# A change to a kernel

A Trainium2 kernel in raw Bass for eight cores. Each change is traced through the code before it is run; then its result is given, and at the end why.

## The inputs

From the reference program:

~~~python
D_MODEL = 1024
BATCH = 1
SEQ = 1024
DEPTH = 1
SSM_EXPAND = 2
SSM_D_INNER = SSM_EXPAND * D_MODEL
SSM_HEAD_DIM = 64
SSM_HEADS = SSM_D_INNER // SSM_HEAD_DIM
SSM_GROUPS = 8
SSM_STATE = 128
SSM_CONV = 4
SSM_CHUNK = 256
SSM_XBC = SSM_D_INNER + 2 * SSM_GROUPS * SSM_STATE
SC_WIDTH = D_MODEL
SC_CONV = 3
D_IN_PROJ = SSM_D_INNER + SSM_XBC + SSM_HEADS + 4 * SC_WIDTH
SPLIT_Z = SSM_D_INNER
SPLIT_XBC = SPLIT_Z + SSM_XBC
SPLIT_DT = SPLIT_XBC + SSM_HEADS
SPLIT_SCB = SPLIT_DT + SC_WIDTH
SPLIT_SCC = SPLIT_SCB + SC_WIDTH
SPLIT_SCX = SPLIT_SCC + SC_WIDTH
N_BRANCH = 2
DN_ALPHA = (2 * DEPTH) ** 0.25
DN_BETA = (8 * DEPTH) ** -0.25
LN_EPS = 1e-5
RMS_EPS = 1e-5
DT_MIN = 1e-3
DT_MAX = 1e-1
kernel_name = "hybrid_ssd_shortconv_gated_merge"
_drawn_inputs = setup_inputs
def setup_inputs(seed: int = 0) -> dict:
    key = jax.random.key(seed)
    ks = jax.random.split(key, 20)
    f32 = jnp.float32
    nrm = lambda k, shape, sc: jax.random.normal(k, shape, f32) * sc
    u_dt = jax.random.uniform(ks[7], (DEPTH, SSM_HEADS), f32)
    dt0 = jnp.exp(u_dt * (math.log(DT_MAX) - math.log(DT_MIN)) + math.log(DT_MIN))
    dt_bias = dt0 + jnp.log(-jnp.expm1(-dt0))
    return {
        "x": nrm(ks[0], (BATCH, SEQ, D_MODEL), 1.0),
        "c": nrm(ks[1], (BATCH, D_MODEL), 1.0),
        "w_mod": nrm(ks[2], (DEPTH, D_MODEL, 3 * D_MODEL), 0.5 * D_MODEL ** -0.5),
        "b_mod": nrm(ks[3], (DEPTH, 3 * D_MODEL), 0.01),
        "w_in": nrm(ks[4], (DEPTH, D_MODEL, D_IN_PROJ), D_MODEL ** -0.5),
        "conv_ssm_w": nrm(ks[5], (DEPTH, SSM_CONV, SSM_XBC), SSM_CONV ** -0.5),
        "conv_ssm_b": nrm(ks[6], (DEPTH, SSM_XBC), 0.01),
        "dt_bias": dt_bias,
        "a_log": jnp.log(jax.random.uniform(ks[8], (DEPTH, SSM_HEADS), f32, 1.0, 16.0)),
        "d_skip": 1.0 + nrm(ks[9], (DEPTH, SSM_HEADS), 0.1),
        "ssm_norm_w": 1.0 + nrm(ks[10], (DEPTH, SSM_D_INNER), 0.1),
        "conv_sc_w": nrm(ks[11], (DEPTH, SC_CONV, SC_WIDTH), SC_CONV ** -0.5),
        "w_branch_a": nrm(ks[12], (DEPTH, SSM_D_INNER, D_MODEL), DN_BETA * SSM_D_INNER ** -0.5),
        "w_branch_b": nrm(ks[13], (DEPTH, SC_WIDTH, D_MODEL), DN_BETA * SC_WIDTH ** -0.5),
        "w_gate": nrm(ks[14], (DEPTH, D_MODEL, N_BRANCH * D_MODEL), D_MODEL ** -0.5),
        "b_gate": nrm(ks[15], (DEPTH, N_BRANCH * D_MODEL), 0.01),
        "w_out": nrm(ks[16], (DEPTH, D_MODEL, D_MODEL), DN_BETA * D_MODEL ** -0.5),
        "ln_g": 1.0 + nrm(ks[17], (DEPTH, D_MODEL), 0.1),
        "ln_b": nrm(ks[18], (DEPTH, D_MODEL), 0.01),
    }
def setup_inputs(seed=0):
    import zlib
    import numpy as np
    out = dict(_drawn_inputs(seed))
    spreads = {}
    factors = {'b_mod': 8.0,
     'conv_ssm_b': 8.0,
     'd_skip': 8.0,
     'ssm_norm_w': 6.386,
     'b_gate': 30.065,
     'ln_b': 5.848}
    for name, (base, spread) in spreads.items():
        noise = np.random.default_rng([zlib.crc32(name.encode()), seed]).standard_normal(out[name].shape)
        drawn = base * np.exp(spread * noise) if base else spread * noise
        out[name] = __import__('jax').numpy.asarray(drawn.astype(out[name].dtype))
    for name, factor in factors.items():
        out[name] = (out[name] * factor).astype(out[name].dtype)
    return out
~~~

## The kernel

This version passes the check below. Parts that the changes do not touch are left out, as marked.

~~~python
import numpy as np
import concourse.bass as bass
from concourse import mybir
F32 = mybir.dt.float32
F32R = mybir.dt.float32r
ALU = mybir.AluOpType
ACT = mybir.ActivationFunctionType
N_CORES = 8
P = 128
SEQ = 1024
D = 1024
KT = D // P
CH = SEQ // P
OWN = SEQ - P
HALF = 512
QUARTER = 256
INNER = 2 * D
GROUPS = 8
GW = INNER // GROUPS
HEADS = 32
HPG = HEADS // GROUPS
HD = INNER // HEADS
HALO = 4
WIN = P + HALO
LN_EPS = 1e-5
RMS_EPS = 1e-5
ALPHA = 2.0 ** 0.25
X_COL = INNER
B_COL = X_COL + INNER
C_COL = B_COL + GROUPS * P
DT_COL = C_COL + GROUPS * P
SCB_COL = DT_COL + HEADS
SCC_COL = SCB_COL + D
SCX_COL = SCC_COL + D
SCG_COL = SCX_COL + D
CONV_W = 0
CONV_B = CONV_W + 4 * 32
SC_W = CONV_B + 32
B_MOD = SC_W + 3 * 8
NORM_W = B_MOD + 16
C_VEC = NORM_W + 16
MASK = C_VEC + 8
N_PAR = MASK + CH
R_DTB, R_ALOG, R_DSKIP, R_GATE = 0, HEADS, 2 * HEADS, 3 * HEADS
R_MOD = R_GATE + 2 * D
R_LNG = R_MOD + D
R_LNB = R_LNG + D
R_C = R_LNB + D
N_ROWS = R_C + D
RAW, RING = 3, 5
TAIL_RAW = 8
TAIL_EARLY = 4
AHEAD = RING - 1
CV = 2
X_BY_SCALAR = 5
MOD_RING = 2
WIN_RING = 3
LO_PARTS = 2
LO_COLS = HALF // LO_PARTS
def schedule():
    own = {
        3: ([("C", 1)], [("SG", 0)]), 4: ([("SCC", 1)], [("SCX", 1)]), 5: ([], [("SB", 0)]),
        6: ([("C", 2)], [("SG", 1)]), 7: ([("SCC", 2), ("WA", 0)], [("WA", 1), ("SCX", 2)]), 8: ([], [("Z", 1)]),
        9: ([("C", 3)], [("SB", 1)]), 10: ([("SCC", 3), ("WA", 2)], [("WA", 3), ("SCX", 3)]), 11: ([], [("GT", 2)]),
        12: ([("C", 4)], []), 13: ([("SCC", 4), ("WA", 4)], [("WA", 5), ("SCX", 4)]), 14: ([], [("Z", 2)]),
        15: ([("C", 5)], []), 16: ([("SCC", 5), ("WA", 6)], [("WA", 7), ("SCX", 5)]), 17: ([], [("GT", 3)]),
        18: ([("C", 6)], [("SCC", 6)]), 19: ([("SCC", 7), ("WA", 8)], [("WA", 9), ("SCX", 6)]), 20: ([], [("Z", 3)]),
        21: ([("WA", 10), ("C", 7)], [("SCX", 7), ("WA", 11)]), 22: ([], [("GT", 1)]),
    }
    gate_mods = {5: (0,), 7: (1,), 8: (2,), 10: (3,), 11: (4,), 13: (5,), 14: (6,), 16: (7,), 17: (8,)}
    between = {16: [("qT", 0)], 19: [("gate", 0)], 22: [("qT", 1)]}
    jobs = [("first", 0), ("lo", ("P", 2, 0)), ("tap", 0), ("tap", 1),
            ("dt", 0), ("conv", 0), ("conv", 1), ("P", 2), ("dtT", 0), ("Q", 2), ("T", 0),
            ("tap", 2), ("C", 0), ("SCC", 0), ("decay", 0), ("hi", ("P", 3, 0)),
            ("conv", 2), ("Z", 0), ("T", 1), ("SCX", 0)]
    for i in range(3, 3 * GROUPS - 1):
        g, r = divmod(i, 3)
        jobs += [("P", i)] + (between.get(i, []) if r else [("A", g - 1)]) + [("Q", i), ("T", i - 1), ("tap", i)]
        jobs += own[i][0] + [("conv", i)] + own[i][1]
        jobs += [("mod", m) for m in gate_mods.get(i, ())] + [(("state", "y", "yT")[r], g - 1)]
        jobs += [("rms", g - 1)] if r == 2 else []
    i, g = 3 * GROUPS - 1, GROUPS - 1
    jobs += [("rms", g - 1), ("P", i), ("yT", g - 1), ("Q", i), ("tap", i), ("hi", ("WA", 2 * g - 1, 0)), ("conv", i),
             ("T", i - 1), ("WA", 2 * g - 2), ("GT", 0), ("T", i), ("WA", 2 * g - 1), ("A", g),
             ("state", g), ("WB", 0), ("y", g), ("WB", 1), ("yT", g), ("rms", g), ("WB", 2), ("WA", 2 * g), ("mix", 0),
             ("WB", 3), ("mT", 0), ("WA", 2 * g + 1), ("mix", 1), ("WO", 0), ("mT", 1), ("WO", 2), ("WO", 1), ("WO", 3)]
    return jobs
WINDOWS = ("C", "SCC", "SCX")
N_UNITS = {"first": 2, "P": 1, "Z": 4, "SG": 4, "SB": 4, "GT": 4,
           "WB": 2, "WA": 1, "WO": 2}
WHOLE = ("WB", "WO")
N_TFILLS = {"dt": 2, "dtT": 1, "decay": 1, "T": 2, "A": 1, "state": 1, "y": 1, "yT": 1, "qT": 1, "mT": 1, "gate": 2}
N_OFILLS = {"C": 1, "SCC": 1, "SCX": 1, "Z": 1, "SG": 1, "SB": 1, "GT": 1, "WB": 1, "WA": 1, "WO": 1}
def numbered():
    unit, tfill, ofill = {}, {}, {}
    n = t = o = 0
    for job in schedule():
        unit[job], tfill[job], ofill[job] = n, t, o
        n += N_UNITS.get(job[0], 0)
        t += N_TFILLS.get(job[0], 0)
        if job[0] in ("WB", "WO") and job[1] % 2:
            ofill[job] = ofill[(job[0], job[1] - 1)]
        else:
            o += N_OFILLS.get(job[0], 0)
    return unit, tfill, ofill, n
def tile_kind(i):
    return divmod(i, 3)
def conv_tile(i):
    g, r = tile_kind(i)
    return 16 + g if r == 0 else 2 * g + r - 1
def build(nc, x, par_in, rows_in, w_mod, w_mod_gate, w_dt, w_units, w_windows, out):
    jobs = schedule()
    unit, tfill, ofill, n_units = numbered()
    vector_units = [unit[(i[0], i[1])] + i[2] for kind, i in jobs if kind == "lo"]
    whole_units = [unit[job] + k for job in jobs if job[0] in WHOLE for k in range(N_UNITS[job[0]])]
    def lo_by_vector(n):
        return n in vector_units
    def slot_before(n):
        return max(m for m in range(n % RING, n, RING) if m not in whole_units)
    def split_count(n):
        return sum(m not in whole_units for m in range(n + 1))
    def lo_value(n):
        return sum(lo_by_vector(m) == lo_by_vector(n) and m not in whole_units for m in range(n + 1))
    top = [1152]
    def place(name, shape, dt=F32, at=None):
        size = (4 * int(np.prod(shape[1:])) + 31) // 32 * 32
        where = top[0] if at is None else at
        if at is None:
            top[0] += size
        return nc.alloc_sbuf_tensor_at(name, shape, dt, offset=where)
    u2 = place("u2", [P, 2, KT, SEQ], F32R)
    u_at = top[0] - 64 * 1024
    w_sc = place("w_sc", [P, 2, KT, D], at=u_at)
    raw = place("raw", [P, RAW, 1024])
    w_hi = place("w_hi", [P, RING, 1024], F32R)
    w_lo = place("w_lo", [P, RING, 1024], F32R)
# ... lines 137 to 144 left out
    xt_at = top[0]
# ... lines 146 to 152 left out
    h_f = place("h_f", [P, KT, P])
# ... lines 154 to 198 left out
    mv = place("mv", [P, CH, 2])
    rstd = place("rstd", [P, CH])
    shift_x = place("shift_x", [P, CH], at=xw_at + 7424)
    sq = place("sq", [P, GROUPS])
    y_rstd = place("y_rstd", [P, GROUPS])
    eps = place("eps", [P, 2])
    std_e = place("std_e", [P, 2])
    stats_e, mv_e, rstd_e = stats[:].rearrange("p a b c -> p (a b) c"), mv[:, 0, :], rstd[:, 0:1]
    assert top[0] <= nc.sbuf_usable_end, (top[0], nc.sbuf_usable_end)
    raw_tail = place("raw_tail", [P, KT, SEQ], at=u_at + 32 * 1024)
    mx = place("mx", [P, D], at=u_at)
    m_f = place("m_f", [P, KT, P], at=u_at + 4096)
    res = place("res", [P, D], at=u_at + 12288)
    ob = place("ob", [P, D], at=u_at + 16384)
    mb = place("mb", [P, D], at=u_at + 24576)
    x_own = place("x_own", [P, D], at=u_at + 8192)
    lng_b = place("lng_b", [P, D], at=u_at + 20480)
    lnb_b = place("lnb_b", [P, D], at=u_at + 28672)
    pair = [nc.alloc_psum_tensor(f"pair{k}", [P, SEQ], F32) for k in range(2)]
    tbs = nc.alloc_psum_tensor("tbs", [P, SEQ], F32)
    tb = [tbs[:, HALF * k:HALF * (k + 1)] for k in range(2)]
    ows = nc.alloc_psum_tensor("ows", [P, SEQ], F32)
    ow = [ows[:, HALF * k:HALF * (k + 1)] for k in range(2)]
    last_columns = tb[tfill[("mT", 0)] % 2][:, 0:QUARTER]
    S = nc.alloc_semaphore
    consts = S("consts")
# ... lines 225 to 232 left out
    used = S("units_multiplied")
    t_filled, t_free = S("t_filled"), [S("t_free0"), S("t_free1")]
# ... lines 235 to 238 left out
    mod_ready, gate_s, b1_s = S("mod_ready"), S("gate_steps"), S("scale_bias_plus_one")
    x_filled, uf_s, um_s, uhi_s = S("x_filled"), S("u_written"), S("u_masked"), S("u_hi")
    ulo_pool, ulo_vec = S("u_lo_by_pool"), S("u_lo_by_vector")
    tap_s, conv_s, silu_s, silu_half_s = S("first_tap"), S("taps_added"), S("tile_ready"), S("last_tile_half_ready")
    dt_sum_s, dts, dta, exp_a_s = S("dt_parts_added"), S("dt_steps"), S("dt_act_steps"), S("exp_a_ready")
    bo_s = S("b_own_copied")
    c_s, c_ready, v_s = S("c_taps"), S("c_ready"), S("v_steps")
    am_s = S("am_ready")
    st_s, m_s, comb_s, sq_s = S("state_copied"), S("m_ready"), S("combine_steps"), S("squared")
    ms_s, y_rstd_s = S("y_mean_square"), S("y_rstd_ready")
    yhi_s = S("y_hi_written")
    tg_s = S("tg_ready")
    bg_in, x_own_in, late_in, last_s = S("gate_block_bias_in"), S("x_own_in"), S("late_in"), S("last_columns")
    mb_s, mx_s, fin_s = S("mix_prepared"), S("mixed"), S("final_steps")
    out_ready, out_s = S("out_weighted"), S("out_stored")
    std_s, root_vec = S("last_root_by_scalar"), S("last_inverse_root")
    GT_ORDER = [i for kind, i in jobs if kind == "GT"]
    win_jobs = [job for job in jobs if job[0] in WINDOWS]
    win_count = win_jobs.index
    tail = unit[("WB", 0)]
    last_branch_bank = pair[0][:, 0:HALF]
    def raw_slot(n):
        m = n - tail
        if m < 0:
            return n % RAW
        turn = m % (RAW + TAIL_RAW)
        if TAIL_EARLY <= turn < TAIL_EARLY + RAW:
            return (tail - RAW + turn - TAIL_EARLY) % RAW
        return RAW + (turn if turn < TAIL_EARLY else turn - RAW)
    def raw_loads(n):
        return sum(raw_slot(m) == raw_slot(n) for m in range(n + 1))
    def raw_unit(n):
        slot = raw_slot(n)
        if slot < RAW:
            return raw[:, slot, :].rearrange("p (j c) -> p j c", j=2)
        h, s = divmod(slot - RAW, TAIL_EARLY)
        return raw_tail[:, 2 * s:2 * s + 2, HALF * h:HALF * (h + 1)]
    def hi_unit(n):
        return w_hi[:, n % RING, :].rearrange("p (j c) -> p j c", j=2)
    def lo_unit(n):
        return w_lo[:, n % RING, :].rearrange("p (j c) -> p j c", j=2)
    def last_unit(job):
        return unit[job] + N_UNITS[job[0]] - 1
    def wait_used(eng, job):
        eng.wait_ge(used, last_unit(job) + 1)
    def wait_window(eng, job):
        eng.wait_ge(win_used, win_count(job) + 1)
    def wait_t(eng, t):
        eng.wait_ge(t_filled, t + 1)
    def wait_t_read(eng, t):
        eng.wait_ge(t_free[t % 2], t // 2 + 1)
    def wait_o_read(eng, o):
        eng.wait_ge(o_free[o % 2], o // 2 + 1)
    def wait_lo(eng, n):
        eng.wait_ge(lo_vec if lo_by_vector(n) else lo_pool, lo_value(n))
    def x_bank(kt):
        return pair[1] if kt == 1 else tbs
    def u_steps(kt, h):
        return 2 * kt + h + 1
    def wait_u_lo(eng, kt):
        eng.wait_ge(ulo_pool, min(kt + 1, KT - 1))
        eng.wait_ge(ulo_vec, kt + 1 if kt < KT - 1 else KT + 1)
    def bg_of(k):
        return bg_last if k == len(GT_ORDER) - 1 else bg_row
    def heads_of(row, g, n=HPG, h0=0):
        return row[:, HPG * g + h0:HPG * g + h0 + n]
    with nc.Block() as block:
        @block.sync
        def _(sp):
            def load_gate_mod(m):
                if m >= MOD_RING:
                    sp.wait_ge(gate_s, m - MOD_RING + 1)
                if m < KT:
                    sp.dma_start(wm[:, m % MOD_RING, :], w_mod_gate[m]).then_inc(mod_in[m % MOD_RING], 16)
                else:
                    sp.dma_start(wm[0:1, m % MOD_RING, :], rows_in[0:1, R_MOD:R_MOD + D]).then_inc(mod_in[m % MOD_RING], 16)
            def load_unit(n):
                if tail <= n < tail + TAIL_EARLY:
                    wait_used(sp, ("P", 3 * GROUPS - 1))
                elif tail + TAIL_EARLY + RAW <= n < tail + RAW + TAIL_RAW:
                    wait_used(sp, ("GT", 0))
                elif n >= RAW:
                    before = n - (RAW + TAIL_RAW if n >= tail + RAW + TAIL_RAW else RAW + TAIL_EARLY if n >= tail else RAW)
                    if before in whole_units:
                        sp.wait_ge(used, before + 1)
                    else:
                        wait_lo(sp, before)
                sp.dma_start(raw_unit(n), w_units[n].rearrange("p (j c) -> p j c", j=2)).then_inc(raw_in[raw_slot(n)], 16)
            def load_x(first, end):
                for c in range(first, end):
                    sp.dma_start(xt[:, c, :], x[P * c:P * (c + 1), :]).then_inc(x_in[c], 16)
            def load_mod(kt):
                for a in range(2):
                    sp.dma_start(w_sc[:, a, kt, :], w_mod[kt, a]).then_inc(sc_in[kt][a], 16)
# ... lines 333 to 344 left out
            def load_window(job):
                k = win_count(job)
                if k >= WIN_RING:
                    sp.wait_ge(win_used, k - WIN_RING + 1)
                sp.dma_start(w_win[:, k % WIN_RING, :], w_windows[k]).then_inc(win_in[k % WIN_RING], 16)
            gt_loaded = [0]
            def load_gate_bias():
                k = gt_loaded[0]
                gt_loaded[0] += 1
                if k == len(GT_ORDER) - 1:
                    sp.wait_ge(gate_s, KT + 1)
                elif k:
                    wait_o_read(sp, ofill[("GT", GT_ORDER[k - 1])])
                sp.dma_start(bg_of(k)[:],
                             rows_in[0:1, R_GATE + HALF * GT_ORDER[k]:R_GATE + HALF * (GT_ORDER[k] + 1)]
                             .partition_broadcast(P).rearrange("p a d -> p (a d)")).then_inc(bg_in, 16)
# ... lines 361 to 389 left out
        def _(act):
            a_ = nc.scalar
            split = [0]
            def split_hi(upto):
                while split[0] <= min(upto, n_units - 1):
                    n = split[0]
                    split[0] += 1
                    if n in whole_units:
                        continue
                    act.wait_ge(raw_in[raw_slot(n)], 16 * raw_loads(n))
                    if n >= RING:
                        act.wait_ge(used, slot_before(n) + 1)
                    a_.copy(hi_unit(n), raw_unit(n)).then_inc(hi_done, 1)
            def normalise(c):
                act.wait_ge(rstd_s, c // (CH // 2) + 1)
                a_.activation(xt[:, c, :], xt[:, c, :], ACT.Identity, bias=shift_x[:, c:c + 1],
                              scale=rstd[:, c:c + 1]).then_inc(xn_act, 1)
# ... lines 407 to 433 left out
            for job in jobs:
                kind, i = job
                t, o = tfill[job], ofill[job]
                decays_follow = kind == "P" and i >= 3 and tile_kind(i)[1] == 0
# ... lines 438 to 448 left out
                elif kind == "tap":
# ... lines 450 to 453 left out
                    if i >= CV:
                        wait_t(act, tfill[("T", i - CV)] + 1)
                        if tile_kind(i - CV)[1] == 0:
                            act.wait_ge(bo_s, tile_kind(i - CV)[0] + 1)
# ... lines 458 to 464 left out
                elif kind == "conv":
                    act.wait_ge(conv_s, 3 * (i + 1))
                    if i < 3 * GROUPS - 1:
                        a_.activation(cv[:, i % CV, :], cv[:, i % CV, :], ACT.Silu).then_inc(silu_s, 1)
                    else:
                        for h in range(2):
# ... lines 471 to 473 left out
                elif kind == "dtT":
                    act.wait_ge(dts, 1)
                    a_.activation(dtv[2][:], dtv[1][:], ACT.Exp, scale=-1.0).then_inc(dta, 1)
                    act.wait_ge(dts, 2)
                    a_.activation(dtv[4][:], dtv[3][:], ACT.Ln).then_inc(dta, 1)
                elif kind == "decay":
                    wait_t(act, t)
                    a_.activation(wdec[:, 0:CH - 1, :].rearrange("p c h -> p (c h)"), tb[t % 2][:, 0:HEADS * (CH - 1)],
                                  ACT.Exp).then_inc(dta, 1)
                    a_.activation(dec_in[:], tb[t % 2][:, 256:256 + HEADS], ACT.Exp).then_inc(t_free[t % 2], 1)
                elif kind == "T" and tile_kind(i)[1] == 0:
                    g = tile_kind(i)[0]
                    act.wait_ge(silu_s, i + 1)
                    if g:
                        wait_t(act, tfill[("state", g - 1)])
                    a_.copy(b_own[:], cv[:, i % CV, OWN:SEQ]).then_inc(bo_s, 1)
                    for k in range(2):
                        n_c = (4, 3)[k]
                        wait_t(act, t + k)
                        a_.copy(bt[:, 4 * k:4 * k + n_c, :],
                                tb[(t + k) % 2][:, 0:P * n_c].rearrange("p (c n) -> p c n", c=n_c)
                                ).then_inc(t_free[(t + k) % 2], 1)
                elif kind == "C":
                    wait_o_read(act, o)
                    a_.activation(c_own[:, i % 2, :], c_own[:, i % 2, :], ACT.Silu).then_inc(c_ready, 1)
                elif kind == "SCC":
                    wait_window(act, job)
                    if i >= 2:
                        act.wait_ge(v_s, 3 * (i - 2) + 1)
                    a_.copy(scc[:, i % 2, :], ow[o % 2][:, 0:WIN]).then_inc(o_free[o % 2], 1)
                elif kind in ("Z", "SG"):
                    dst = (sz if kind == "Z" else q)[:, HALF * i:HALF * (i + 1)]
                    wait_used(act, job)
                    a_.activation(dst, ow[o % 2][:], ACT.Silu).then_inc(o_free[o % 2], 1)
                elif kind == "GT":
                    wait_o_read(act, o)
                    a_.activation(tg[:, HALF * i:HALF * (i + 1)], tz[:], ACT.Tanh, scale=0.5).then_inc(tg_s, 1)
                elif kind == "A":
                    if i:
                        wait_t(act, tfill[("y", i - 1)])
                    wait_t(act, t)
                    a_.activation(e_s[:].rearrange("p h l -> p (h l)"), tb[t % 2][:], ACT.Exp
                                  ).then_inc(t_free[t % 2], 1)
                    split_hi(unit[job] - 1 + AHEAD)
                elif kind == "gate":
                    for b in range(2):
                        wait_t(act, t + b)
                        a_.copy(acc_g[:, HALF * b:HALF * (b + 1)], tb[(t + b) % 2][:]).then_inc(t_free[(t + b) % 2], 1)
                elif kind == "yT":
                    wait_t(act, t)
                    if i:
                        wait_used(act, ("WA", 2 * i - 1))
                    for j in range(2):
                        a_.activation(y_hi[:, j, :], tb[t % 2][:, P * j:P * (j + 1)], ACT.Copy,
                                      scale=par[:, NORM_W + 2 * i + j:NORM_W + 2 * i + j + 1]).then_inc(yhi_s, 1)
                elif kind == "rms":
                    act.wait_ge(comb_s, 4 * (i + 1))
                    if i:
                        act.wait_ge(sq_s, i)
                    a_.activation(yt[:], y_g[:, i % 2, :], ACT.Square, accum_out=sq[:, i:i + 1]).then_inc(sq_s, 1)
                elif kind == "mT":
                    wait_t(act, t)
                    a_.copy(m_f[:, 4 * i:4 * i + 4, :], tb[t % 2][:].rearrange("p (c n) -> p c n", c=4)
                            ).then_inc(t_free[t % 2], 1)
            act.wait_ge(consts, 7)
            a_.activation(std_e[:, 0:1], eps[:, 0:1], ACT.Sqrt, bias=eps[:, 0:1], scale=1.0).then_inc(std_s, 1)
            act.wait_ge(fin_s, 11)
            a_.activation(std_e[:, 1:2], mv_e[:, 1:2], ACT.Sqrt, bias=eps[:, 0:1], scale=1.0).then_inc(std_s, 1)
        @block.gpsimd
        def _(pool):
            g_ = nc.gpsimd
            g_.memset(mhalf[:], -0.5).then_inc(consts, 1)
            g_.memset(ones[:], 1.0).then_inc(consts, 1)
            pool.wait_ge(consts, 2)
            g_.affine_select(out=ident[:], in_=ones[:], compare_op=ALU.is_equal, fill=0.0, base=0,
                             pattern=[[-1, P]], channel_multiplier=1).then_inc(consts, 1)
# ... lines 550 to 556 left out
            def split_lo(n):
                pool.wait_ge(hi_done, split_count(n))
                for j in range(2):
                    for h in range(LO_PARTS):
                        cs = slice(LO_COLS * h, LO_COLS * (h + 1))
                        last = g_.tensor_tensor(lo_unit(n)[:, j, cs], raw_unit(n)[:, j, cs], hi_unit(n)[:, j, cs],
                                                ALU.subtract)
                last.then_inc(lo_pool, 1)
            roots = [0]
            def inverse_root(out, var, scale, eps, root, done):
                roots[0] += 1
                g_.tensor_scalar(ms[:, 0:root], var, scale, eps, ALU.mult, ALU.add).then_inc(var_s, 1)
                pool.wait_ge(var_s, roots[0])
                g_.tensor_tensor(out, ms[:, 0:root], mhalf[:, 0:root], ALU.pow).then_inc(done, 1)
            def x_rstd(half):
                cs = slice(CH // 2 * half, CH // 2 * (half + 1))
                pool.wait_ge(ln_s, 3 * CH // 2 * (half + 1))
                inverse_root(rstd[:, cs], mv[:, cs, 1], 1.0, LN_EPS, CH // 2, root_s)
            def y_root(g):
                pool.wait_ge(sq_s, g + 1)
                inverse_root(y_rstd[:, g:g + 1], sq[:, g:g + 1], 1.0 / GW, RMS_EPS, 1, y_rstd_s)
# ... lines 578 to 583 left out
            def u_mask(kt):
                for h in range(2):
                    ends = uf[:, kt % 2, HALF * h:HALF * (h + 1)].rearrange("p (c n) -> p c n", c=4)[:, :, P - HALO:P]
                    mask = par[:, MASK + 4 * h:MASK + 4 * h + 4].unsqueeze(2).broadcast_to([P, 4, HALO])
                    pool.wait_ge(uf_s, u_steps(kt, h))
                    g_.tensor_tensor(ends, ends, mask, ALU.mult).then_inc(um_s, 1)
            def u_lo(kt):
                pool.wait_ge(uhi_s, u_steps(kt, 0))
                for part in range(LO_PARTS):
                    cs = slice(LO_COLS * part, LO_COLS * (part + 1))
                    last = g_.tensor_tensor(u2[:, 1, kt, cs], uf[:, kt % 2, cs], u2[:, 0, kt, cs], ALU.subtract)
                last.then_inc(ulo_pool, 1)
# ... lines 596 to 601 left out
            pool.wait_ge(wdt_hi_s, 1)
            g_.tensor_tensor(wdt[:, :, HEADS:2 * HEADS], wdt_raw[:], wdt[:, :, 0:HEADS], ALU.subtract).then_inc(wdt_lo_s, 1)
            am_at = {unit[("P", min(3 * g + 3, 3 * GROUPS - 1))]: g for g in range(GROUPS)}
            root_at = {unit[("WA", 2 * g)]: g for g in range(GROUPS - 2)}
            root_at[unit[("GT", 0)] + 2] = GROUPS - 2
            root_at[last_unit(("WB", 3))] = GROUPS - 1
            for n in range(2, n_units):
# ... lines 609 to 612 left out
                if n in am_at:
                    g = am_at[n]
                    pool.wait_ge(dts, 13)
                    wait_t(pool, tfill[("decay", 0)])
                    if g:
                        wait_t(pool, tfill[("A", g - 1)])
                    for am, a_own in ((am_hi, a_hi), (am_lo, a_lo)):
                        g_.tensor_tensor(am[:], tri[:].unsqueeze(1).broadcast_to([P, HPG, P]),
# ... lines 621 to 623 left out
        def _(dve):
            v = nc.vector
            def x_rstd(half):
                cs = slice(CH // 2 * half, CH // 2 * (half + 1))
                dve.wait_ge(root_s, half + 1)
                v.scalar_tensor_tensor(out=shift_x[:, cs], in0=mv[:, cs, 0], scalar=-1.0, in1=rstd[:, cs],
                                       op0=ALU.mult, op1=ALU.mult).then_inc(rstd_s, 1)
            def x_stats(c):
                dve.wait_ge(x_in[c], 16)
                if c >= 2:
                    dve.wait_ge(ln_s, 3 * (c - 1))
                for k in range(2):
                    v.bn_stats(stats[:, c % 2, k, :], xt[:, c, HALF * k:HALF * (k + 1)]).then_inc(ln_s, 1)
                dve.wait_ge(ln_s, 3 * c + 2)
                v.bn_aggr(mv[:, c, :], stats[:, c % 2, :, :].rearrange("p a b -> p (a b)")).then_inc(ln_s, 1)
            def add_mod(kt):
                if kt == 0:
                    dve.wait_ge(c_bank_s, 1)
                    dve.wait_ge(b1_s, 1)
                for a, start, total in ((0, par[:, B_MOD + kt:B_MOD + kt + 1], shift), (1, b_scale1[:, kt:kt + 1], scale1)):
                    dve.wait_ge(sc_in[kt][a], 16)
                    v.tensor_tensor_reduce(out=w_sc[:, a, kt, :], in0=w_sc[:, a, kt, :], in1=ows[:], scale=1.0, scalar=start,
                                           op0=ALU.mult, op1=ALU.add, accum_out=total[:, kt:kt + 1]).then_inc(mod_ready, 1)
            def add_gate_mod(m):
                dve.wait_ge(mod_in[m % MOD_RING], 16 * (m // MOD_RING + 1))
                rows = wm[:, m % MOD_RING, :]
                if m:
                    dve.wait_ge(gate_s, m)
                if m == 0:
                    v.tensor_scalar(acc_g[:], rows, par[:, C_VEC:C_VEC + 1], None, ALU.mult).then_inc(gate_s, 1)
                elif m < KT:
                    v.scalar_tensor_tensor(out=acc_g[:], in0=rows, scalar=par[:, C_VEC + m:C_VEC + m + 1], in1=acc_g[:],
                                           op0=ALU.mult, op1=ALU.add).then_inc(gate_s, 1)
                else:
                    v.tensor_tensor(acc_g[0:1, :], acc_g[0:1, :], rows[0:1, :], ALU.add).then_inc(gate_s, 1)
            def split_lo(n):
                dve.wait_ge(hi_done, split_count(n))
                v.tensor_tensor(lo_unit(n), raw_unit(n), hi_unit(n), ALU.subtract).then_inc(lo_vec, 1)
# ... lines 662 to 673 left out
            def u_lo(kt, h):
                hs = slice(HALF * h, HALF * (h + 1))
                dve.wait_ge(uhi_s, u_steps(kt, h))
                v.tensor_tensor(u2[:, 1, kt, hs], uf[:, kt % 2, hs], u2[:, 0, kt, hs], ALU.subtract).then_inc(ulo_vec, 1)
# ... lines 678 to 685 left out
                def done(ins):
                    step[0] += 1
                    ins.then_inc(dts, 1)
# ... lines 689 to 725 left out
            for job in jobs:
# ... lines 727 to 806 left out
                elif kind == "state":
                    wait_t(dve, t)
                    if i:
                        wait_t(dve, tfill[("y", i - 1)])
                    v.tensor_copy(st[:], tb[t % 2][:, 0:GW]).then_inc(st_s, 1)
                    if i:
                        dve.wait_ge(m_s, i)
                    v.tensor_tensor(cbm[:], tb[t % 2][:, GW:GW + P], tri[:], ALU.mult).then_inc(t_free[t % 2], 1)
                    wait_t_read(dve, t)
                    wait_t_read(dve, tfill[("A", i)])
                    v.tensor_tensor(e_s[:], e_s[:], cbm[:].unsqueeze(1).broadcast_to([P, HPG, P]), ALU.mult
                                    ).then_inc(m_s, 1)
                elif kind == "y":
                    bank = tb[t % 2]
                    wait_t(dve, t)
                    if i >= 2:
                        wait_t(dve, tfill[("yT", i - 2)])
                    if i:
                        dve.wait_ge(sq_s, i)
# ... lines 826 to 831 left out
                    dve.wait_ge(comb_s, 4 * i + 2)
                    v.tensor_tensor(yt[:], yt[:], bank[:, GW:2 * GW], ALU.add).then_inc(t_free[t % 2], 1)
                    wait_t_read(dve, t)
                    wait_o_read(dve, ofill[("Z", i // 2)])
                    v.tensor_tensor(y_g[:, i % 2, :], yt[:], sz[:, GW * i:GW * (i + 1)], ALU.mult).then_inc(comb_s, 2)
                elif kind == "yT":
                    wait_t(dve, t)
                    dve.wait_ge(yhi_s, 2 * i + 2)
                    for j in range(2):
                        ins = v.scalar_tensor_tensor(out=y_lo[:, j, :], in0=tb[t % 2][:, P * j:P * (j + 1)],
                                                     scalar=par[:, NORM_W + 2 * i + j:NORM_W + 2 * i + j + 1],
                                                     in1=y_hi[:, j, :], op0=ALU.mult, op1=ALU.subtract)
                    ins.then_inc(t_free[t % 2], 1)
                elif kind == "WA":
                    g, b = divmod(i, 2)
# ... lines 847 to 869 left out
                elif kind == "WB":
# ... lines 871 to 878 left out
                    else:
                        wait_used(dve, job)
                        v.scalar_tensor_tensor(out=mb[:, h], in0=tg[:, D + HALF * b:D + HALF * (b + 1)], scalar=1.0,
                                               in1=ow[o % 2][:], op0=ALU.add, op1=ALU.mult).then_inc(o_free[o % 2], 1)
                        wait_o_read(dve, o)
                        dve.wait_ge(mb_s, 4 * b + 2)
                        v.tensor_tensor(mb[:, h], mb[:, h], ya[:, h], ALU.add).then_inc(mb_s, 2)
                elif kind == "qT":
                    wait_t(dve, t)
                    wait_o_read(dve, ofill[("SCX", 4 * i + 3)])
                    v.tensor_tensor(h_f[:, 4 * i:4 * i + 4, :].rearrange("p c n -> p (c n)"), tb[t % 2][:],
                                    v_sc[:, 4 * i:4 * i + 4, :].rearrange("p c n -> p (c n)"), ALU.mult
                                    ).then_inc(t_free[t % 2], 1)
                elif kind == "WO" and i % 2:
                    b = i // 2
                    dve.wait_ge(x_own_in, 16)
                    wait_t_read(dve, tfill[("gate", 0)] + b)
                    for first, groups, before in ([(0, 2, 0)] if b == 0 else [(2, 1, 4), (3, 1, 7)]):
                        h = slice(QUARTER * first, QUARTER * (first + groups))
                        dve.wait_ge(last_s, max(first, 1))
                        v.scalar_tensor_tensor(out=res[:, h], in0=last_columns if first == 3 else ows[:, h], scalar=0.5, in1=acc_g[:, h],
                                               op0=ALU.mult, op1=ALU.mult).then_inc(fin_s, 1)
                        dve.wait_ge(fin_s, before + 1)
                        v.scalar_tensor_tensor(out=res[:, h], in0=x_own[:, h], scalar=ALPHA, in1=res[:, h], op0=ALU.mult,
                                               op1=ALU.add).then_inc(fin_s, 1)
                        dve.wait_ge(fin_s, before + 2)
                        for k in range(first, first + groups):
                            v.bn_stats(stats_e[:, k, :], res[:, QUARTER * k:QUARTER * (k + 1)]).then_inc(fin_s, 1)
            dve.wait_ge(fin_s, 10)
            v.bn_aggr(mv_e, stats_e.rearrange("p a b -> p (a b)")).then_inc(fin_s, 1)
            dve.wait_ge(fin_s, 11)
            dve.wait_ge(late_in, 32)
            for b in range(2):
                h = slice(HALF * b, HALF * (b + 1))
                v.scalar_tensor_tensor(out=res[:, h], in0=res[:, h], scalar=mv_e[:, 0:1], in1=lng_b[:, h],
                                       op0=ALU.subtract, op1=ALU.mult).then_inc(out_ready, 1)
                if b == 0:
                    dve.wait_ge(std_s, 2)
# ... lines 917 to 924 left out
        def _(pe):
            mm = nc.tensor.matmul
            tr = nc.tensor.transpose
            def three(bank, s_hi, s_lo, m_hi, m_lo, start, stop):
                mm(bank, s_hi, m_hi, start=start, stop=False)
                mm(bank, s_hi, m_lo, start=False, stop=False)
                return mm(bank, s_lo, m_hi, start=False, stop=stop)
            def tile_part(n, i, h, ks):
                s, hs = n % RING, slice(HALF * h, HALF * (h + 1))
                for k in ks:
                    f = slice(P * k, P * (k + 1))
                    last = three(pair[i % 2][:, hs], w_hi[:, s, f], w_lo[:, s, f], u2[:, 0, k, hs], u2[:, 1, k, hs],
                                 k == 0, k == KT - 1)
                return last
            def unit_block(bank, n, j, hi, lo):
                wait_lo(pe, n)
                for k in (2 * j, 2 * j + 1):
                    s, cs = n % RING, slice(HALF * (k % 2), HALF * (k % 2 + 1))
                    last = three(bank[:], hi[:, k, :], lo[:, k, :], w_hi[:, s, cs], w_lo[:, s, cs], k == 0, k == KT - 1)
                last.then_inc(used, 1)
            def whole_block(bank, n, j, rows):
                pe.wait_ge(raw_in[raw_slot(n)], 16 * raw_loads(n))
                for k in (2 * j, 2 * j + 1):
                    last = mm(bank[:], rows[:, k, :], raw_unit(n)[:, k % 2, :], start=k == 0, stop=k == KT - 1)
                last.then_inc(used, 1)
            def t_bank(t):
                if t >= 2:
                    wait_t_read(pe, t - 2)
                return tb[t % 2]
            def o_bank(o):
                if o >= 2:
                    wait_o_read(pe, o - 2)
                return ow[o % 2]
            def x_transposes(kt):
                for c in range(CH):
                    if kt >= 2 and c % 4 == 0:
                        pe.wait_ge(uf_s, u_steps(kt - 1 if kt > 2 else 0, c // 4))
                    if kt == 0 and c % 4 == 0:
                        pe.wait_ge(xn_act, X_BY_SCALAR if c else CH // 2)
                    if kt == 0 and X_BY_SCALAR <= c < CH - 1:
                        pe.wait_ge(xn_vec, c - X_BY_SCALAR + 1)
                    if kt == 0 and c == CH - 1:
                        pe.wait_ge(xn_pool, 1)
                    last = tr(x_bank(kt)[:, P * c:P * (c + 1)], xt[:, c, P * kt:P * (kt + 1)], ident[:])
                last.then_inc(x_filled, 1)
            def first_hi(n, k, lo_of_weights):
                f = slice(P * k, P * (k + 1))
                w = (w_lo if lo_of_weights else w_hi)[:, n % RING, f]
                for h in range(2):
                    hs = slice(HALF * h, HALF * (h + 1))
                    pe.wait_ge(uhi_s, u_steps(k, h))
                    mm(pair[n][:, hs], w, u2[:, 0, k, hs], start=k == 0 and not lo_of_weights, stop=False)
            def first_lo(n, k):
                f = slice(P * k, P * (k + 1))
                for h in range(2):
                    hs = slice(HALF * h, HALF * (h + 1))
                    last = mm(pair[n][:, hs], w_hi[:, n % RING, f], u2[:, 1, k, hs], start=False, stop=k == KT - 1)
                if k == KT - 1:
                    last.then_inc(used, 1)
# ... lines 984 to 1009 left out
            for job in jobs:
# ... lines 1011 to 1024 left out
                elif kind == "Q":
                    tile_part(unit[("P", i)], i, 1, range(KT)).then_inc(used, 1)
                elif kind == "dtT":
                    bank = t_bank(t)
                    for k in range(2):
                        wait_t_read(pe, tfill[("dt", 0)] + k)
                    for c in range(CH):
                        last = tr(bank[:, 2 * HEADS * c:2 * HEADS * (c + 1)], dt_raw[:, P * c:P * (c + 1)],
                                  ident[0:2 * HEADS, 0:2 * HEADS])
                    last.then_inc(t_filled, 1)
                elif kind == "decay":
# ... lines 1036 to 1038 left out
                    for d in range(1, CH - 1):
                        mm(bank[:, 0:HEADS * (CH - 1 - d)], ones[:], a_t[:, d:CH - 1, :], start=False, stop=d == CH - 2)
                    mm(bank[:, 256:256 + HEADS], tri[:], a_t[:, CH - 1, :], start=True, stop=True).then_inc(t_filled, 1)
                elif kind == "T":
                    for h in range(2):
# ... lines 1044 to 1053 left out
                    bank, w = o_bank(o), win_count(job)
                    pe.wait_ge(win_in[w % WIN_RING], 16 * (w // WIN_RING + 1))
                    if w == 0:
                        pe.wait_ge(uwin_s, KT)
                    for k in range(KT):
                        last = mm(bank[:, 0:WIN], w_win[:, w % WIN_RING, P * k:P * (k + 1)], u_win[:, k, :],
                                  start=k == 0, stop=k == KT - 1)
                    last.then_inc(win_used, 1)
                elif kind in ("Z", "SG", "SB", "GT"):
                    bank = o_bank(o)
                    for j in range(4):
                        unit_block(bank, n + j, j, u2[:, 0, :, OWN:SEQ], u2[:, 1, :, OWN:SEQ])
                elif kind == "WO" and i:
                    bank = ow[o % 2] if i % 2 else o_bank(o)
                    wait_t_read(pe, tfill[("mT", i % 2)])
                    for j in range(2):
                        pe.wait_ge(raw_in[raw_slot(n + j)], 16 * raw_loads(n + j))
                    def columns(cs, n0, ks, dst=None):
                        for k in ks:
                            last = mm(bank[:, cs] if dst is None else dst, m_f[:, k, :], raw_unit(n0 + (k % 4) // 2)[:, k % 2, cs], start=k == 0,
                                      stop=k == KT - 1)
                        return last
                    low, high, half = slice(0, QUARTER), slice(QUARTER, HALF), KT // 2
                    if i == 1:
                        columns(slice(0, HALF), n, range(half, KT)).then_inc(last_s, 1)
                    elif i == 2:
                        columns(low, n, range(half))
                    else:
                        columns(low, n, range(half, KT)).then_inc(last_s, 1)
                        columns(high, unit[("WO", 2)], range(half), last_columns)
                        columns(high, n, range(half, KT), last_columns).then_inc(last_s, 1)
                elif kind in ("WB", "WO"):
                    bank = ow[o % 2] if i % 2 else o_bank(o)
                    for j in range(2):
                        if kind == "WB":
                            wait_t_read(pe, tfill[("qT", i % 2)])
                        else:
                            wait_t_read(pe, tfill[("mT", i % 2)])
                        whole_block(bank, n + j, 2 * (i % 2) + j, h_f if kind == "WB" else m_f)
                elif kind == "A":
                    bank = t_bank(t)
                    pe.wait_ge(am_s, 2 * i + 2)
                    mm(bank[:], strict_r[:], am_hi[:].rearrange("p h l -> p (h l)"), start=True, stop=False)
                    mm(bank[:], strict_r[:], am_lo[:].rearrange("p h l -> p (h l)"), start=False, stop=True
                       ).then_inc(t_filled, 1)
                elif kind == "state":
                    bank = t_bank(t)
                    for r in range(3):
                        for k in range(2):
                            wait_t_read(pe, tfill[("T", 3 * i + r)] + k)
                    pe.wait_ge(bo_s, i + 1)
                    pe.wait_ge(c_ready, i + 1)
                    for c in range(CH - 1):
                        mm(bank[:, 0:GW], bt[:, c, :], xw[:, c, :], start=c == 0, stop=c == CH - 2)
                    mm(bank[:, GW:GW + P], b_own[:], c_own[:, i % 2, :], start=True, stop=True).then_inc(t_filled, 1)
                elif kind == "y":
                    bank = t_bank(t)
# ... lines 1111 to 1123 left out
                elif kind == "WA":
                    g = i // 2
                    bank, s = last_branch_bank if i == 2 * GROUPS - 1 else o_bank(o), n % RING
                    wait_t_read(pe, tfill[("yT", g)])
                    wait_lo(pe, n)
                    for j in range(2):
                        cs = slice(HALF * j, HALF * (j + 1))
                        last = three(bank[:], y_hi[:, j, :], y_lo[:, j, :], w_hi[:, s, cs], w_lo[:, s, cs],
                                     j == 0, j == 1)
                    last.then_inc(used, 1)
                elif kind == "qT":
                    bank = t_bank(t)
# ... lines 1136 to 1151 left out
    def stationary(w):
        return [w.reshape(KT, P, P).transpose(1, 0, 2).reshape(P, KT * P)]
    def moving(w):
        return [w[2 * P * j:2 * P * (j + 1)].reshape(2, P, HALF).transpose(1, 0, 2).reshape(P, 2 * HALF)
                for j in range(w.shape[0] // (2 * P))]
    def prefix(i):
        g, r = tile_kind(i)
        c0 = B_COL + P * g if r == 0 else X_COL + GW * g + P * (r - 1)
        return stationary(w_in[:, c0:c0 + P])
    units, windows = [], []
    for kind, i in schedule():
# ... lines 1163 to 1166 left out
        elif kind in WINDOWS:
            c0 = {"C": C_COL, "SCC": SCC_COL, "SCX": SCX_COL}[kind] + P * i
            windows += stationary(w_in[:, c0:c0 + P])
        elif kind in ("Z", "SG", "SB"):
# ... lines 1171 to 1182 left out
def kernel(**inputs):
# ... lines 1184 to 1187 left out
    columns = lambda row: row.reshape(-1, P).T
# ... lines 1189 to 1202 left out
    for core in range(N_CORES):
# ... lines 1204 to 1211 left out
    given = {name: nc.dram_tensor(name, value.shape, F32, kind="ExternalInput").ap() for name, value in in_maps[0].items()}
    out = nc.dram_tensor("out", (P, D), F32, kind="ExternalOutput").ap()
# ... lines 1214 to 1218 left out
~~~

## The check

Each version is built for the chip and then run in the instruction-level simulator with its race detector on. The run must end, and the outputs must be finite and agree with the reference within bounds. A version can fail by a data race, a semaphore race, a deadlock, NaN or inf, wrong values, a read of memory that it has not written, or a refusal by the build. The simulator fills memory that was never written with NaN and refuses most reads of bytes that still belong to an earlier tile.

## Change 1, to the kernel above

~~~diff
--- before.py
+++ after.py
@@ -88,7 +88,7 @@
 WINDOWS = ("C", "SCC", "SCX")
 N_UNITS = {"first": 2, "P": 1, "Z": 4, "SG": 4, "SB": 4, "GT": 4,
            "WB": 2, "WA": 1, "WO": 2}
-WHOLE = ("WB", "WO")
+WHOLE = (("WB", 0), ("WB", 1), ("WB", 2), ("WB", 3), ("WO", 2), ("WO", 3))
 N_TFILLS = {"dt": 2, "dtT": 1, "decay": 1, "T": 2, "A": 1, "state": 1, "y": 1, "yT": 1, "qT": 1, "mT": 1, "gate": 2}
 N_OFILLS = {"C": 1, "SCC": 1, "SCX": 1, "Z": 1, "SG": 1, "SB": 1, "GT": 1, "WB": 1, "WA": 1, "WO": 1}
 def numbered():
@@ -112,7 +112,7 @@
     jobs = schedule()
     unit, tfill, ofill, n_units = numbered()
     vector_units = [unit[(i[0], i[1])] + i[2] for kind, i in jobs if kind == "lo"]
-    whole_units = [unit[job] + k for job in jobs if job[0] in WHOLE for k in range(N_UNITS[job[0]])]
+    whole_units = [unit[job] + k for job in jobs if job in WHOLE for k in range(N_UNITS[job[0]])]
     def lo_by_vector(n):
         return n in vector_units
     def slot_before(n):
@@ -208,8 +208,10 @@
     raw_tail = place("raw_tail", [P, KT, SEQ], at=u_at + 32 * 1024)
     mx = place("mx", [P, D], at=u_at)
     m_f = place("m_f", [P, KT, P], at=u_at + 4096)
-    res = place("res", [P, D], at=u_at + 12288)
-    ob = place("ob", [P, D], at=u_at + 16384)
+    m_hi = place("m_hi", [P, KT, P], F32R, at=u_at + 12288)
+    m_lo = place("m_lo", [P, KT, P], F32R, at=u_at + 16384)
+    res = place("res", [P, D], at=xt_at)
+    ob = place("ob", [P, D], at=xt_at + 4096)
     mb = place("mb", [P, D], at=u_at + 24576)
     x_own = place("x_own", [P, D], at=u_at + 8192)
     lng_b = place("lng_b", [P, D], at=u_at + 20480)
@@ -248,6 +250,7 @@
     ms_s, y_rstd_s = S("y_mean_square"), S("y_rstd_ready")
     yhi_s = S("y_hi_written")
     tg_s = S("tg_ready")
+    m_hi_s, m_lo_s = S("m_hi_written"), S("m_lo_written")
     bg_in, x_own_in, late_in, last_s = S("gate_block_bias_in"), S("x_own_in"), S("late_in"), S("last_columns")
     mb_s, mx_s, fin_s = S("mix_prepared"), S("mixed"), S("final_steps")
     out_ready, out_s = S("out_weighted"), S("out_stored")
@@ -533,8 +536,9 @@
                     a_.activation(yt[:], y_g[:, i % 2, :], ACT.Square, accum_out=sq[:, i:i + 1]).then_inc(sq_s, 1)
                 elif kind == "mT":
                     wait_t(act, t)
-                    a_.copy(m_f[:, 4 * i:4 * i + 4, :], tb[t % 2][:].rearrange("p (c n) -> p c n", c=4)
-                            ).then_inc(t_free[t % 2], 1)
+                    four = slice(4 * i, 4 * i + 4)
+                    a_.copy(m_hi[:, four, :], tb[t % 2][:].rearrange("p (c n) -> p c n", c=4)).then_inc(m_hi_s, 1)
+                    a_.copy(m_f[:, four, :], tb[t % 2][:].rearrange("p (c n) -> p c n", c=4)).then_inc(t_free[t % 2], 1)
             act.wait_ge(consts, 7)
             a_.activation(std_e[:, 0:1], eps[:, 0:1], ACT.Sqrt, bias=eps[:, 0:1], scale=1.0).then_inc(std_s, 1)
             act.wait_ge(fin_s, 11)
@@ -889,6 +893,10 @@
                     v.tensor_tensor(h_f[:, 4 * i:4 * i + 4, :].rearrange("p c n -> p (c n)"), tb[t % 2][:],
                                     v_sc[:, 4 * i:4 * i + 4, :].rearrange("p c n -> p (c n)"), ALU.mult
                                     ).then_inc(t_free[t % 2], 1)
+                elif kind == "mT":
+                    wait_t_read(dve, t)
+                    four = slice(4 * i, 4 * i + 4)
+                    v.tensor_tensor(m_lo[:, four, :], m_f[:, four, :], m_hi[:, four, :], ALU.subtract).then_inc(m_lo_s, 1)
                 elif kind == "WO" and i % 2:
                     b = i // 2
                     dve.wait_ge(x_own_in, 16)
@@ -1063,7 +1071,25 @@
                     bank = o_bank(o)
                     for j in range(4):
                         unit_block(bank, n + j, j, u2[:, 0, :, OWN:SEQ], u2[:, 1, :, OWN:SEQ])
-                elif kind == "WO" and i:
+                elif kind == "WO" and i < 2:
+                    bank = ow[o % 2] if i else o_bank(o)
+                    pe.wait_ge(m_hi_s, i + 1)
+                    for j in range(2):
+                        wait_lo(pe, n + j)
+                        for k in (4 * i + 2 * j, 4 * i + 2 * j + 1):
+                            s, cs = (n + j) % RING, slice(HALF * (k % 2), HALF * (k % 2 + 1))
+                            mm(bank[:], m_hi[:, k, :], w_hi[:, s, cs], start=k == 0, stop=False)
+                            mm(bank[:], m_hi[:, k, :], w_lo[:, s, cs], start=False, stop=False)
+                    pe.wait_ge(m_lo_s, i + 1)
+                    for j in range(2):
+                        for k in (4 * i + 2 * j, 4 * i + 2 * j + 1):
+                            s, cs = (n + j) % RING, slice(HALF * (k % 2), HALF * (k % 2 + 1))
+                            last = mm(bank[:], m_lo[:, k, :], w_hi[:, s, cs], start=False, stop=k == KT - 1)
+                        if i == 0:
+                            last.then_inc(used, 1)
+                    if i:
+                        last.then_inc(last_s, 1)
+                elif kind == "WO":
                     bank = ow[o % 2] if i % 2 else o_bank(o)
                     wait_t_read(pe, tfill[("mT", i % 2)])
                     for j in range(2):
@@ -1074,22 +1100,17 @@
                                       stop=k == KT - 1)
                         return last
                     low, high, half = slice(0, QUARTER), slice(QUARTER, HALF), KT // 2
-                    if i == 1:
-                        columns(slice(0, HALF), n, range(half, KT)).then_inc(last_s, 1)
-                    elif i == 2:
+                    if i == 2:
                         columns(low, n, range(half))
                     else:
                         columns(low, n, range(half, KT)).then_inc(last_s, 1)
                         columns(high, unit[("WO", 2)], range(half), last_columns)
                         columns(high, n, range(half, KT), last_columns).then_inc(last_s, 1)
-                elif kind in ("WB", "WO"):
+                elif kind == "WB":
                     bank = ow[o % 2] if i % 2 else o_bank(o)
                     for j in range(2):
-                        if kind == "WB":
-                            wait_t_read(pe, tfill[("qT", i % 2)])
-                        else:
-                            wait_t_read(pe, tfill[("mT", i % 2)])
-                        whole_block(bank, n + j, 2 * (i % 2) + j, h_f if kind == "WB" else m_f)
+                        wait_t_read(pe, tfill[("qT", i % 2)])
+                        whole_block(bank, n + j, 2 * (i % 2) + j, h_f)
                 elif kind == "A":
                     bank = t_bank(t)
                     pe.wait_ge(am_s, 2 * i + 2)
~~~

### Trace

1. The diff, in order.
- `WHOLE` becomes a tuple of jobs. WO0 and WO1 leave it, so their four units become split units (hi and lo).
- `whole_units` tests `job in WHOLE`.
- `m_hi` and `m_lo` (F32R, 4096 bytes each) take u_at+12288 and u_at+16384. `res` and `ob` move to xt_at and xt_at+4096.
- Semaphores `m_hi_s` and `m_lo_s` are new.
- Scalar `mT` makes two copies from the PSUM bank.
- Vector `mT` is new and writes `m_lo`.
- The tensor engine gets a three-product branch for WO0 and WO1. The old `i == 1` case and the WO arm of `whole_block` go.

2. Unit numbers, counted from tail = `unit[("WB", 0)]`. WB0 is 0,1; WB1 2,3; WB2 4,5; WA14 6; WB3 7,8; WA15 9; WO0 10,11; WO2 12,13; WO1 14,15; WO3 16,17. Whole units now are 0–5, 7, 8, 12, 13, 16, 17. The tail's split units are 6, 9, 10, 11, 14, 15.

3. Raw slots: do the loads still wait for the right reader? With turn = m % 11, unit 10 has slot 10, unit 11 slot 3, 12 slot 4, 13 slot 5, 14 slot 6, and 15, 16, 17 the three small slots. Units 11 to 17 have `before` = 0 to 6. Units 0 to 5 are whole and use `used >= before + 1`; 6 is WA14 and uses `wait_lo`. None of these changed class. `raw_loads` does not depend on class. No newly split unit is ever a `before`, because that would need a unit 21. Closed.

4. Are the `w_hi`/`w_lo` ring slots free? `slot_before(10)` walks 5 and 0 (whole) back to -5, the first GT0 unit. `slot_before(11)` = 6 (WA14). `slot_before(14)` = 9 (WA15). `slot_before(15)` = 10, WO0's first unit, so `used >= tail + 11`. In WO0 the increment for j=0 hangs on its last `m_lo` product, after every `w_lo` product of both units. The Trainium skill's TensorE page says matmuls start and complete in program order, so unit 10's slot is free by then. The pool's write of `w_lo` follows `hi_done >= split_count(n)`, which follows the same wait. Closed.

5. Counts. `split_count`, `lo_value` and `split_hi`'s `continue` all use the same `whole_units`. Each newly split unit adds one `hi_done` and one `lo_pool`; none is a vector unit, since the printed `lo` job names P2. The pool loop's call of `split_lo` is left out (609–612); the loop reaches `n_units`, so units 10, 11, 14 and 15 are in its range. `used` still gets two increments from WO0 and none from WO1, as the old `whole_block` and `columns` gave. `last_s` still goes 1 (WO1), 2, 3 (WO3).

6. Can the scalar engine block itself? The general call of `split_hi` is left out; the printed call uses `unit[job] - 1 + AHEAD`. With that bound, mT0 (unit 9) reaches 12, so unit 11 waits for WA14, already earlier on the tensor queue. mT1 (unit 12) reaches 15, so it waits for WO0's first unit before mT1's copies.
WO0 needs `m_hi_s >= 1` (scalar mT0, earlier), lo of 10 and 11 (pool after hi, earlier), and `m_lo_s >= 1` (vector mT0, after scalar mT0). None needs mT1. Then WO2 follows tensor mT1 and waits for mT0's bank read, and WO1 needs `m_hi_s >= 2`, `m_lo_s >= 2` and lo of 14 and 15. Vector mT1 sits before the WO1 job, where vector first waits on `last_s`. No cycle shows.

7. Accumulation. WO0: k=0 hi·hi has `start=True`; everything else has `start=False`. The hi products run k = 0..3, then `m_lo` k = 0..3. WO1: k = 4..7, with stop only on the last `m_lo` product, k=7. WO2 opens between them, but in the other `ow` bank, through `o_bank(o)` of the next fill. The zero region of a starting matmul is one bank, so WO0's bits survive. Each k gets hi·hi, hi·lo, lo·hi, the same three terms as `three`. Indices: unit n+j with k % 2 picks the half, as in `unit_block`. Correct sum.

8. Scalar `mT`: two reads of `tb[t % 2]`, the first raising `m_hi_s`, the second `t_free`. Is the first copy complete when vector sees only `t_free`? The scalar queue is strict FIFO by the skill's PSUM page, but that alone could be dispatch order. The tensor engine has its own wait on `m_hi_s`. For vector, the signalling copy is the following one on the same engine; `decay` likewise has its first PSUM read covered by the second activation's `t_free`, and vector's two `y_lo` writes are published by the last increment alone. That is the model this kernel's check accepted, for reads on this engine and writes on vector. It remains the thinner ordering, with a small doubt.

9. Vector `mT` reads `m_f` and `m_hi`, both SBUF at partition 0, so both inputs share a quadrant. It writes F32R `m_lo` from a subtract, the same kind of operand as `y_lo`. It does not touch PSUM, so `last_columns`, in mT0's bank, meets no new reader. WO3 still writes there after the `mT` reads: `wait_t_read` on mT0 in WO2 and on mT1 in WO3.

10. Place of `m_hi` and `m_lo`. `u2` is 64 KiB; its hi half covers u_at to u_at+32768. `mx` 0–4096, `m_f` to 8192, `x_own` to 12288, `m_hi` to 16384, `m_lo` to 20480, `lng_b` to 24576, `mb` to 28672, `lnb_b` to 32768: no overlap. The last reader of `u2` rows 3 and 4 is GT0, before mT0 on the tensor queue; the scalar write follows `wait_t(act, t)` of mT0. `raw_tail` is the other half. Closed.

11. `res` and `ob` at xt_at: who still lives in those 8192 bytes? The lines around xt_at (146–152) are left out. `xt` itself dies after the early transposes. `res` is first written after `last_s >= 1`, when tensor has passed WB3 and WA15, and vector has passed the mixes. Only a tensor read late, such as `acc_g`, would clash, and nothing printed puts it there. `ob` is touched later still. Their growth in `top` is zero, since both use `at=`.

12. Dtypes on the array: `m_hi`/`m_lo` with `w_hi`/`w_lo` are all F32R; WO2 and WO3 keep fp32 `m_f` with fp32 `raw_unit`. Each `m_f` half is written before its `t_free`, which WO2 and WO3 wait for. The hi/lo split drops only lo·lo, as every other block does.

13. Weighing. No certain fault was found. The riskiest new access is unit 15's overwrite of unit 10's weights, closed by `act.wait_ge(used, slot_before(n) + 1)` with the increment on WO0's last product of that unit. What remains is a hidden tenant at xt_at (a race or wrong values) and the `m_hi` read ordered through the later copy. The forecast is a pass.

Verdict before the run: it passes the check (chance of passing: 84 in 100).

### Result

The version passed the check.

## Why change 1 passed

A near version failed with a data race:

~~~text
PsumBankConflict: PSUM bank conflict (core 0): DVE READ(tbs) and the earlier Activation READ(tbs) both use PSUM bank 4, partitions 0-31, and nothing orders them: the earlier instruction is Activation instruction #278 and engine DVE is only synchronized with Activation instructions through #277.
Prior Instruction I-1155 : ACT TensorCopy out=[dt.float32@m_f_127_set:[[1024, 128], [1, 512]]] in=[dt.float32@tbs_set:[[1024, 128], [1, 512]]]  update:S[m_copied]++1
[cut]
~~~

From that version to this one (the hunks that bear on the fault; 2 others are left out):

~~~diff
--- before.py
+++ after.py
@@ -539,5 +539,5 @@
                     four = slice(4 * i, 4 * i + 4)
                     a_.copy(m_hi[:, four, :], tb[t % 2][:].rearrange("p (c n) -> p c n", c=4)).then_inc(m_hi_s, 1)
-                    a_.copy(m_f[:, four, :], tb[t % 2][:].rearrange("p (c n) -> p c n", c=4)).then_inc(m_f_s, 1)
+                    a_.copy(m_f[:, four, :], tb[t % 2][:].rearrange("p (c n) -> p c n", c=4)).then_inc(t_free[t % 2], 1)
             act.wait_ge(consts, 7)
             a_.activation(std_e[:, 0:1], eps[:, 0:1], ACT.Sqrt, bias=eps[:, 0:1], scale=1.0).then_inc(std_s, 1)
@@ -895,9 +895,7 @@
                                     ).then_inc(t_free[t % 2], 1)
                 elif kind == "mT":
-                    wait_t(dve, t)
-                    dve.wait_ge(m_hi_s, i + 1)
+                    wait_t_read(dve, t)
                     four = slice(4 * i, 4 * i + 4)
-                    v.tensor_tensor(m_lo[:, four, :], tb[t % 2][:].rearrange("p (c n) -> p c n", c=4), m_hi[:, four, :],
-                                    ALU.subtract).then_inc(t_free[t % 2], 1)
+                    v.tensor_tensor(m_lo[:, four, :], m_f[:, four, :], m_hi[:, four, :], ALU.subtract).then_inc(m_lo_s, 1)
                 elif kind == "WO" and i % 2:
                     b = i // 2
@@ -1077,10 +1075,15 @@
                     bank = ow[o % 2] if i else o_bank(o)
                     pe.wait_ge(m_hi_s, i + 1)
-                    wait_t_read(pe, tfill[("mT", i)])
                     for j in range(2):
                         wait_lo(pe, n + j)
                         for k in (4 * i + 2 * j, 4 * i + 2 * j + 1):
                             s, cs = (n + j) % RING, slice(HALF * (k % 2), HALF * (k % 2 + 1))
-                            last = three(bank[:], m_hi[:, k, :], m_lo[:, k, :], w_hi[:, s, cs], w_lo[:, s, cs], k == 0, k == KT - 1)
+                            mm(bank[:], m_hi[:, k, :], w_hi[:, s, cs], start=k == 0, stop=False)
+                            mm(bank[:], m_hi[:, k, :], w_lo[:, s, cs], start=False, stop=False)
+                    pe.wait_ge(m_lo_s, i + 1)
+                    for j in range(2):
+                        for k in (4 * i + 2 * j, 4 * i + 2 * j + 1):
+                            s, cs = (n + j) % RING, slice(HALF * (k % 2), HALF * (k % 2 + 1))
+                            last = mm(bank[:], m_lo[:, k, :], w_hi[:, s, cs], start=False, stop=k == KT - 1)
                         if i == 0:
                             last.then_inc(used, 1)
~~~

The easiest place to break is the bank that the `mT` transposes fill. Scalar now reads it twice, for `m_hi` and then `m_f`, and vector must form `m_lo` from the same values.

In the near version vector read `tb[t % 2]` itself after `dve.wait_ge(m_hi_s, i + 1)`. That wait covers only the first scalar copy. The second, `m_f`, raised `m_copied`, on which vector did not wait. The message names this pair: the Activation copy into `m_f` is #278, vector is synchronized only through #277, and both read bank 4, partitions 0-31.

The rule comes from the Trainium skill's PSUM page: two engines may not use one bank and quadrant at once, reads against reads included. The message applies it.

This version keeps it in two ways. The `m_f` copy raises `t_free[t % 2]`, and vector starts with `wait_t_read(dve, t)`, so it waits for the later scalar read, and with it the earlier one on that FIFO queue. Vector then subtracts `m_hi` from `m_f`, both SBUF, and leaves the bank alone. Because `t_free` no longer means that `m_lo` exists, the tensor engine has its own `pe.wait_ge(m_lo_s, i + 1)` before the `m_lo` products. Behaviour on a chip: not run.

The trace in hindsight. The forecast was right. Steps 8 and 9 decided it: vector waits for the `m_f` copy and "does not touch PSUM". The bank conflict between two readers was never named, and step 13 ranked the unit 15 overwrite as riskiest.

Step 9, "meets no new reader": false, the added `a_.copy(m_hi...)` is a new read of mT0's bank, ordered by the following copy's `t_free`.

Step 12, "as every other block does": false, WB blocks are single products through `whole_block`, with no split.

The unit, slot and `used` numbers recount correctly. The pass settles, for the simulator, step 8's doubt and the unseen tenants at `xt_at`. Step 11 rested on left-out lines, as did steps 5 and 6 for the pool and scalar split calls, and step 9 for the dtype of `y_lo`.

To carry over. When a second engine gets a derived value from a PSUM bank that another engine reads more than once, check, for instance, that its wait covers the last of those reads, or that it reads an SBUF copy instead; two engines' unordered reads of one bank and quadrant also collide.
